# A change to a kernel

A Trainium2 kernel in Tile. Each change is traced through the code before it is run; then its result is given, and at the end why.

## The inputs

From the reference program:

~~~python
D_MODEL = 2048
BATCH = 1
SEQ = 256
DEPTH = 2
N_RET_HEADS = 8
RET_HEAD_DIM = 128
RET_WIDTH = N_RET_HEADS * RET_HEAD_DIM
N_MLA_HEADS = 8
MLA_NOPE_DIM = 128
MLA_ROPE_DIM = 64
MLA_QK_DIM = MLA_NOPE_DIM + MLA_ROPE_DIM
MLA_V_DIM = 128
MLA_Q_RANK = 512
MLA_KV_RANK = 512
MLA_WIDTH = N_MLA_HEADS * MLA_V_DIM
MIX_WIDTH_A = RET_WIDTH + MLA_WIDTH
SPLIT_A = (RET_WIDTH, 2 * RET_WIDTH, 3 * RET_WIDTH,
           3 * RET_WIDTH + MLA_Q_RANK,
           3 * RET_WIDTH + MLA_Q_RANK + MLA_KV_RANK,
           3 * RET_WIDTH + MLA_Q_RANK + MLA_KV_RANK + MLA_ROPE_DIM)
IN_WIDTH_A = SPLIT_A[-1] + MIX_WIDTH_A
CONV_WIDTH = D_MODEL
CONV_KERNEL = 31
IN_WIDTH_C = 3 * CONV_WIDTH
CHUNK = 128
Q_BLOCK = 128
ROPE_BASE = 10000.0
EPS = 1e-6
N_EVEN = (DEPTH + 1) // 2
N_ODD = DEPTH // 2
kernel_name = 'hybrid_retention_mla_conformer'
_drawn_inputs = setup_inputs
def setup_inputs(seed: int = 0) -> dict:
    key = jax.random.key(seed)
    ks = jax.random.split(key, 24)
    f32 = jnp.float32
    def nrm(k, shape, scale):
        return jax.random.normal(k, shape, f32) * scale
    def gain(k, shape):
        return 1.0 + 0.02 * jax.random.normal(k, shape, f32)
    x = jax.random.normal(ks[0], (BATCH, SEQ, D_MODEL), f32)
    offs = jax.random.randint(ks[1], (BATCH, 1), 0, 1024, dtype=jnp.int32)
    positions = offs + jnp.arange(SEQ, dtype=jnp.int32)[None, :]
    E, O = N_EVEN, N_ODD
    return {
        'x': x,
        'positions': positions,
        'a_norm_g': gain(ks[2], (E, D_MODEL)),
        'a_w_in': nrm(ks[3], (E, D_MODEL, IN_WIDTH_A), D_MODEL ** -0.5),
        'a_q_a_norm_g': gain(ks[4], (E, MLA_Q_RANK)),
        'a_w_q_b': nrm(ks[5], (E, MLA_Q_RANK, N_MLA_HEADS * MLA_QK_DIM), MLA_Q_RANK ** -0.5),
        'a_kv_a_norm_g': gain(ks[6], (E, MLA_KV_RANK)),
        'a_w_kv_b': nrm(ks[7], (E, MLA_KV_RANK, N_MLA_HEADS * (MLA_NOPE_DIM + MLA_V_DIM)), MLA_KV_RANK ** -0.5),
        'a_q_norm_g': gain(ks[8], (E, MLA_QK_DIM)),
        'a_k_norm_g': gain(ks[9], (E, MLA_QK_DIM)),
        'a_ret_norm_g': gain(ks[10], (E, RET_WIDTH)),
        'a_w_out': nrm(ks[11], (E, MIX_WIDTH_A, D_MODEL), MIX_WIDTH_A ** -0.5),
        'c_norm_g': gain(ks[12], (O, D_MODEL)),
        'c_w_in': nrm(ks[13], (O, D_MODEL, IN_WIDTH_C), D_MODEL ** -0.5),
        'c_conv_w': nrm(ks[14], (O, CONV_KERNEL, CONV_WIDTH), CONV_KERNEL ** -0.5),
        'c_conv_b': 0.02 * jax.random.normal(ks[15], (O, CONV_WIDTH), f32),
        'c_ln_g': gain(ks[16], (O, CONV_WIDTH)),
        'c_ln_b': 0.02 * jax.random.normal(ks[17], (O, CONV_WIDTH), f32),
        'c_w_out': nrm(ks[18], (O, CONV_WIDTH, D_MODEL), CONV_WIDTH ** -0.5),
    }
def setup_inputs(seed=0):
    import zlib
    import numpy as np
    out = dict(_drawn_inputs(seed))
    spreads = {}
    factors = {'a_norm_g': 3.225,
     'a_q_a_norm_g': 8.0,
     'a_kv_a_norm_g': 8.0,
     'a_q_norm_g': 8.0,
     'a_k_norm_g': 8.0,
     'a_ret_norm_g': 20.629,
     'c_norm_g': 6.096,
     'c_conv_b': 11.728,
     'c_ln_g': 26.868,
     'c_ln_b': 26.642}
    for name, (base, spread) in spreads.items():
        noise = np.random.default_rng([zlib.crc32(name.encode()), seed]).standard_normal(out[name].shape)
        drawn = base * np.exp(spread * noise) if base else spread * noise
        out[name] = __import__('jax').numpy.asarray(drawn.astype(out[name].dtype))
    for name, factor in factors.items():
        out[name] = (out[name] * factor).astype(out[name].dtype)
    return out
~~~

## The kernel

This version passes the check below. Parts that the changes do not touch are left out, as marked.

~~~python
from contextlib import ExitStack
import concourse.bass as bass
import concourse.bacc as bacc
import concourse.tile as tile
from concourse import mybir
F32 = mybir.dt.float32
F32R = mybir.dt.float32r
I32 = mybir.dt.int32
AF = mybir.ActivationFunctionType
ALU = mybir.AluOpType
AX = mybir.AxisListType
PSUM = bass.MemoryType.PSUM
P = 128
T = 256
D = 2048
KT = D // P
EPS = 1e-6
HEADS = 8
RKS = 4
NOPE = 128
ROPE = 64
QK = NOPE + ROPE
# ... lines 23 to 29 stand in the diff
C1 = 6.28125
C2 = 0.0019340515136718750
C3 = TWO_PI - C1 - C2
HALF_PI = 1.5707963267948966
PI_LO = 3.1415925
CA = dict(g=0, invp=16, sgn=17, inv=18)
CA_N = 18 + 32
CB = dict(qa=0, kva=4, ret=8, qn=16, kn=17, cg=18, cb=34, lg=50, lb=66, qr=82, kr=146, cw=210)
CB_1 = 210
CB_N = CB_1 + KT * TAPS
def body(ctx, tc, a):
    nc = tc.nc
    act = nc.scalar.activation
    V = nc.vector
    G = nc.gpsimd
    wpool = ctx.enter_context(tc.tile_pool(name="wpool", bufs=1))
    spool = ctx.enter_context(tc.tile_pool(name="spool", bufs=1))
    cpool = ctx.enter_context(tc.tile_pool(name="cpool", bufs=1))
    tpool = ctx.enter_context(tc.tile_pool(name="tpool", bufs=6))
    mpool = ctx.enter_context(tc.tile_pool(name="mpool", bufs=2))
    psm = ctx.enter_context(tc.tile_pool(name="psm", bufs=4, space=PSUM))
    psx = ctx.enter_context(tc.tile_pool(name="psx", bufs=4, space=PSUM))
    uid = [0]
    def nm(s):
        uid[0] += 1
        return f"{s}_{uid[0]}"
    def slot(i, dt=F32):
        return spool.tile([P, 2048], dt, tag=f"s{i}", name=nm(f"s{i}"))
    def tmp():
        return tpool.tile([P, 512], F32, tag="t", name=nm("t"))
    def small(n=16):
        return mpool.tile([P, n], F32, tag=f"m{n}", name=nm("m"), bufs=12)
    def mmps():
        return psm.tile([P, 512], F32, tag="mm", name=nm("mm"))
    def auxps():
        return psx.tile([P, 512], F32, tag="aux", name=nm("aux"))
    def ts(out, in0, s1, s2, op0, op1, eng=None):
        (eng or V).tensor_scalar(out=out, in0=in0, scalar1=s1, scalar2=s2, op0=op0, op1=op1)
    def tt(out, in0, in1, op, eng=None):
        (eng or V).tensor_tensor(out=out, in0=in0, in1=in1, op=op)
    def stt(out, in0, s, in1, op0, op1):
        V.scalar_tensor_tensor(out=out, in0=in0, scalar=s, in1=in1, op0=op0, op1=op1)
    def two(ap):
        return ap.rearrange("p (a t) -> p a t", a=2)
    def both(ap, n=2):
        return ap.unsqueeze(1).broadcast_to((ap.shape[0], n, ap.shape[1]))
    clock = [0]
    due = []
# ... lines 78 to 83 stand in the diff
            conv_on[0]()
        while True:
            ready = [e for e in due if e[0] <= clock[0] and e[2] is not None]
            if not ready:
                return
# ... lines 89 to 102 stand in the diff
            self.units.append((ap, eng))
            return len(self.units) - 1
        def dma_to(self, u):
            while self.dma_n < min(u + 1, len(self.units)):
# ... lines 107 to 114 stand in the diff
            u, h = divmod(i, 2)
            n = self.units[u][0].shape[1] // 2
            return u, h, n
        def hi_to(self, j):
            while self.hi_n < min(j + 1, 2 * len(self.units)):
                u, h, n = self.part(self.hi_n)
                if h == 0:
                    self.dma_to(u + 2)
                hi = wpool.tile([P, n], F32R, tag="whi", name=nm("whi"), bufs=5)
                act(hi[:, :], self.raw[u][:, h * n:(h + 1) * n], AF.Copy)
                self.hi[self.hi_n] = hi
                self.hi_n += 1
        def lo_to(self, j):
            while self.lo_n < min(j + 1, 2 * len(self.units)):
                u, h, n = self.part(self.lo_n)
                lo = wpool.tile([P, n], F32R, tag="wlo", name=nm("wlo"), bufs=4)
                tt(lo[:, :], self.raw[u][:, h * n:(h + 1) * n], self.hi[self.lo_n][:, :].bitcast(F32),
                   ALU.subtract, self.units[u][1])
                self.lo[self.lo_n] = lo
                self.lo_n += 1
        def half(self, u, h):
# ... lines 136 to 140 left out
    st = Stream()
# ... lines 142 to 144 left out
        mm(ps, lh, rh, start=start, stop=False, skip_group_check=True)
        mm(ps, lh, rl, start=False, stop=False, skip_group_check=True)
        mm(ps, ll, rh, start=False, stop=stop, skip_group_check=True)
    def rs_chain(out, src, dim):
        n = out.shape[1]
        pn = out.shape[0]
        def t():
            return tmp()[:pn, :n] if n > 16 else small()[:pn, :n]
        v = t()
        ts(v, src, 1.0 / dim, EPS, ALU.mult, ALU.add)
        y = t()
        act(y, v, AF.Ln)
        act(y, y, AF.Exp, scale=-0.5)
        q = t()
        stt(q, y, -0.5, y, ALU.mult, ALU.mult)
        tt(q, q, v, ALU.mult)
        stt(out, q, 1.5, y, ALU.add, ALU.mult)
    u_cq = [st.add(a["w_first"][u], V) for u in range(8)]
    u_ckv = [st.add(a["w_in"][i], V) for i in range(4)]
    u_rv = [[st.add(a["w_rv"][2 * c + h], V) for h in range(2)] for c in range(4)]
    u_qk, u_b = {}, {}
    for h in range(HEADS):
        u_qk[h] = [st.add(a["w_in"][4 + 2 * h + i], V) for i in range(2)]
        if h < 7:
            u_b[h] = st.add(a["w_qb"][h] if h < 3 else a["w_kvb"][(2, 3, 0, 1)[h - 3]], V)
    u_gate = [st.add(a["w_in"][20 + i], V) for i in range(16)]
    u_out = [st.add(a["w_out"][i], V) for i in range(16)]
    u_ab = [st.add(a["c_in"][i], G) for i in range(32)]
    u_cg = [st.add(a["c_in"][32 + i], G) for i in range(16)]
    u_co1 = [st.add(a["c_out1"][i], G) for i in range(8)]
    u_co2 = [st.add(a["c_out2"][i], G) for i in range(8)]
    ca = cpool.tile([P, CA_N], F32, name="ca")
    cb = cpool.tile([P, CB_N], F32, name="cb")
    ident = cpool.tile([P, P], F32, name="ident")
    amask = cpool.tile([P, T], F32, name="amask")
    ones = cpool.tile([P, P], F32, name="ones")
    posi = slot(11, I32)
    G.memset(ones[:, :], 1.0)
    nc.sync.dma_start(ca[:, :], a["ca"])
    xr = [slot(0), slot(1)]
    xh = [slot(2, F32R), slot(3, F32R)]
# ... lines 186 to 213 stand in the diff
    def token_cols(dst, acc, dim):
        ps = auxps()
        for t in range(2):
            nc.tensor.matmul(ps[:, t:t + 1], acc[:, t * P:(t + 1) * P], ones[:, 0:1], start=True, stop=True)
        rs_chain(dst, ps[:, 0:2], dim)
    def bcast_rs(dst, acc, dim):
        n = dst.shape[1]
        ps = auxps()
        nc.tensor.matmul(ps[:, :n], ones[:, :], acc, start=True, stop=True)
        rs_chain(dst, ps[:, :n], dim)
    def kgroup(units, ncols, nk, rhs, hook=None):
        banks = [mmps() for _ in range(ncols // 2)]
        total = len(units) * nk
        k = 0
        for u in units:
            for h in range(2):
                hi, lo = st.half(u, h)
                for i in range(nk // 2):
                    if hook:
                        hook(k)
                    for c in range(ncols):
                        o = (i * ncols + c) * P
                        mm3(banks[c // 2][:, (c % 2) * T:(c % 2 + 1) * T],
# ... lines 237 to 239 left out
        return banks
    def col(ps, u, rhs):
        for h in range(2):
            hi, lo = st.half(u, h)
# ... lines 244 to 246 left out
    def pair(us, rhs):
        ps = mmps()
        for c in range(2):
            col(ps[:, c * T:(c + 1) * T], us[c], rhs)
        return ps
    def xrhs(k):
        return kk(xh, k), kk(xl, k)
    ch = slot(7, F32R)
    cl = slot(8, F32R)
    rc = cpool.tile([P, 4], F32, name="rc")
    cosR, sinR = e0[:, 0:T], e0[:, T:2 * T]
    rt = e0[:, 512:1024].rearrange("p (w t s d) -> p w t s d", w=2, t=2, s=2)
    krope = e0[:, 1024:1152].rearrange("p (t d) -> p t d", t=2)
    kbase = e0[:, 1152:1280].rearrange("p (t d) -> p t d", t=2)
    x_split(0)
    st.hi_to(1)
    st.lo_to(1)
    x_split(1)
    st.hi_to(3)
    st.lo_to(2)
    def first_hook(k):
        if k % 2 == 0 and k // 2 + 2 < 8:
            x_split(k // 2 + 2)
    cq = kgroup(u_cq, 4, 2, xrhs, first_hook)
    craw = []
# ... lines 272 to 316 stand in the diff
            g = cb[:, CB["qr"] + 64 * w:CB["qr"] + 64 * w + 64]
            for t in range(2):
                c32, s32 = cos[:, T + 32 * t:T + 32 * t + 32], sin[:, T + 32 * t:T + 32 * t + 32]
# ... lines 320 to 338 stand in the diff
        for uh in range(2):
            for h in range(2):
                hi, lo = st.half(u_rv[c][uh], h)
                for i in range(4):
                    k = uh * 8 + h * 4 + i
                    w = slice(i * RVC, (i + 1) * RVC)
                    rh, rl = xrhs(k)
                    for t in range(2):
                        tk = slice(t * P, (t + 1) * P)
                        mm3(pst[t][:, :RVC], (rh[:, tk], rl[:, tk]), (hi[:, w], lo[:, w]), k == 0, k == KT - 1)
        for t in range(2):
            n = RVC if c < 3 else 208
            act(vret[:, t * 1024 + c * RVC:t * 1024 + c * RVC + n], pst[t][:, 0:n], AF.Copy, scale=Rt[:, t:t + 1])
            if c == 3:
                act(krope[:, t, :], pst[t][:, 208:272], AF.Copy, scale=Rt[:, t:t + 1])
    ksq = cpool.tile([P, 2], F32, name="ksq")
    for t in range(2):
        m = tmp()
        act(m[:, 128:192], krope[:, t, :], AF.Square, accum_out=ksq[:, t:t + 1])
        tt(m[:, 0:64], krope[:, t, :], rt[:, 1, t, 0, :], ALU.mult)
        tt(m[:, 64:96], krope[:, t, 32:64], rt[:, 1, t, 1, 0:32], ALU.mult)
        tt(m[:, 96:128], krope[:, t, 0:32], rt[:, 1, t, 1, 32:64], ALU.mult)
        tt(kbase[:, t, :], m[:, 0:64], m[:, 64:128], ALU.add)
    retn = slot(13)
    ring = slot(1)
    def ret_rope(h, ps):
        m1 = ring[:, (h % 2) * 512:(h % 2) * 512 + 512]
        m2 = tmp()
        tt(two(m1), two(ps[:, :]), both(cosR), ALU.mult)
        tt(two(m2[64:128, :]), two(ps[0:64, :]), both(sinR[0:64, :]), ALU.mult)
        tt(two(m2[0:64, :]), two(ps[64:128, :]), both(sinR[64:128, :]), ALU.mult)
        tt(m1, m1, m2[:, :], ALU.add)
        return m1
    def ret_scores(h, m1):
        sps = auxps()
# ... lines 374 to 376 left out
        tt(s[:, 0:T], sps[:, 0:T], dmask[:, h * T:(h + 1) * T], ALU.mult)
        tt(s[:, T:T + P], sps[:, T:T + P], dmask[:, h * T:h * T + P], ALU.mult)
        later(2, lambda: ret_out(h, s))
    rbank = [None]
    def ret_out(h, s):
        if h % 2 == 0:
            rbank[0] = auxps()
# ... lines 384 to 387 left out
        if h % 2 == 1:
            sqr = tmp()
            act(sqr[:, :], rps[:, :], AF.Square)
            later(1, lambda: ret_norm(h - 1, rps, sqr))
    def ret_norm(h0, rps, sqr):
        rr = tmp()
        bcast_rs(rr[:, :], sqr[:, :], P)
        for i in range(2):
            h = h0 + i
            stt(retn[:, h * T:(h + 1) * T], rps[:, i * T:(i + 1) * T], cb[:, CB["ret"] + h:CB["ret"] + h + 1],
                rr[:, i * T:(i + 1) * T], ALU.mult, ALU.mult)
    vm = slot(11)
    qkr = slot(12)
    qT = slot(14)
    kT = []
    rT = slot(6)
    def bproj(u, base):
        pst = [mmps(), mmps()]
        for h in range(2):
            hi, lo = st.half(u, h)
            for i in range(2):
                k = 2 * h + i
                w = slice(i * 512, (i + 1) * 512)
                for t in range(2):
                    sl = slice(base + k * T + t * P, base + k * T + (t + 1) * P)
                    mm3(pst[t][:, :], (ch[:, sl], cl[:, sl]), (hi[:, w], lo[:, w]), k == 0, k == 3)
        return pst
    def evac_tok(dst, off, pst, which):
        for t in range(2):
            o = t * 1024 + off if which != 2 else t * 512
            r = rc[:, 2 * (which == 1) + t:2 * (which == 1) + t + 1]
# ... lines 419 to 446 stand in the diff
            b3 = m2[:, :].rearrange("p (h d) -> p h d", h=8)
            tt(a3, o3, both(rt[:, 0, t, 0, :], 8), ALU.mult)
# ... lines 449 to 456 stand in the diff
            for t in range(2):
                o = t * 1024 + (2 * hp + i) * P
                nc.tensor.transpose(ps[:, i * T + t * P:i * T + (t + 1) * P], nope[:, o:o + P], ident[:, :])
        act(dst[:, hp * 512:(hp + 1) * 512], ps[:, :], AF.Copy, scale=cb[:, CB["qn"] + which:CB["qn"] + which + 1])
    def transpose_rope(which, pp):
        ps = auxps()
        for i in range(2):
            for t in range(2):
# ... lines 465 to 473 stand in the diff
            later(lag + 2, lambda pp=pp: transpose_rope(which, pp))
    nope = slot(0)
    for h in range(HEADS):
        m1 = ret_rope(h, pair(u_qk[h], xrhs))
        later(4, lambda h=h, m1=m1: ret_scores(h, m1))
        if h < 3:
            pst = bproj(u_b[h], 0)
            if h < 2:
# ... lines 482 to 488 stand in the diff
                evac_tok(vm, (h - 3) * 512, pst, 1)
            else:
                if h == 5:
                    nope = slot(0)
# ... lines 493 to 499 stand in the diff
        sps = auxps()
        rb = (h % 2) * 64
        ro = (h // 2) * T
        qn = qT[:, h * T:(h + 1) * T]
        kn = kT[0][:, h * T:(h + 1) * T]
        qr = rT[rb:rb + 64, ro:ro + T]
        kr = rT[rb:rb + 64, 1024 + ro:1024 + ro + T]
        mm = nc.tensor.matmul
        mm(sps[:, 0:P], qn[:, 0:P], kn[:, 0:P], start=True, stop=False)
        mm(sps[:, 0:P], qr[:, 0:P], kr[:, 0:P], start=False, stop=True)
        mm(sps[:, P:384], qn[:, P:T], kn, start=True, stop=False)
        mm(sps[:, P:384], qr[:, P:T], kr, start=False, stop=True)
        s = asl[0][:, (h % 3) * 384:(h % 3 + 1) * 384]
        mx = small()
        cols = [(0, P), (P, 384)]
        for t in range(2):
            c0, c1 = cols[t]
            V.tensor_tensor_reduce(out=s[:, c0:c1], in0=sps[:, c0:c1], in1=amask[:, T - (c1 - c0):T], scale=1.0, scalar=-3.0e38,
                                   op0=ALU.add, op1=ALU.max, accum_out=mx[:, t:t + 1])
        V.tensor_scalar(out=mx[:, 2:4], in0=mx[:, 0:2], scalar1=-SCALE, scalar2=None, op0=ALU.mult)
        for t in range(2):
            c0, c1 = cols[t]
            act(s[:, c0:c1], s[:, c0:c1], AF.Exp, bias=mx[:, 2 + t:3 + t], scale=SCALE, accum_out=mx[:, 4 + t:5 + t])
        later(1, lambda: att_scale(h, s, mx, cols))
    def att_scale(h, s, mx, cols):
        V.reciprocal(mx[:, 6:8], mx[:, 4:6])
        for t in range(2):
            c0, c1 = cols[t]
            V.tensor_scalar(out=s[:, c0:c1], in0=s[:, c0:c1], scalar1=mx[:, 6 + t:7 + t], scalar2=None, op0=ALU.mult)
        later(2, lambda: att_transpose(h, s))
    def att_transpose(h, s):
        pt = auxps()
        for i in range(3):
            nc.tensor.transpose(pt[:, i * P:(i + 1) * P], s[:, i * P:(i + 1) * P], ident[:, :])
        pT = asl[0][:, 1152 + (h % 2) * 384:1152 + (h % 2 + 1) * 384]
        act(pT, pt[:, 0:384], AF.Copy)
        later(1, lambda: att_out(h, pT))
    def att_out(h, pT):
        ops = auxps()
        nc.tensor.matmul(ops[:, 0:T], vm[:, h * P:(h + 1) * P], pT[:, 0:T], start=True, stop=False)
        nc.tensor.matmul(ops[:, P:T], vm[:, 1024 + h * P:1024 + (h + 1) * P], pT[:, T:384], start=False, stop=True)
# ... lines 541 to 586 stand in the diff
    yl = [slot(4, F32R), slot(5, F32R)]
    nh = [slot(6, F32R), slot(1, F32R)]
    nl = []
    e1 = cpool.tile([P, 1280], F32, tag="e", name="e1")
    acc = e1[:, 0:512]
    R1 = cpool.tile([P, T], F32, tag="R", name="R1")
    def cg(k):
        return cb[:, CB["cg"] + k:CB["cg"] + k + 1]
    for j in range(8):
        ps = pair(u_out[2 * j:2 * j + 2], mrhs)
        o = (j % 4) * 512
        xs = x1[j // 4][:, o:o + 512]
        tt(xs, ps[:, :], xs, ALU.add)
        for i in range(2):
            k = 2 * j + i
            act(kk(yh, k), kk(x1, k), AF.Copy, scale=cg(k))
            stt(kk(yl, k), kk(x1, k), cg(k), kk(yh, k).bitcast(F32), ALU.mult, ALU.subtract)
        if j == 0:
            act(acc, xs, AF.Square)
        else:
            m = tmp()
            act(m[:, :], xs, AF.Square)
            tt(acc, acc, m[:, :], ALU.add)
    tt(acc[:, 0:T], acc[:, 0:T], acc[:, T:512], ALU.add)
# ... lines 611 to 625 stand in the diff
        return kk(nh, k), kk(nl, k)
    UP = TAPS - 1 + T
    upt = [slot(13), slot(9), slot(10)]
    def upad(c, lo, n):
        o = (c % 7) * UP + lo
        return upt[c // 7][:, o:o + n]
# ... lines 632 to 647 stand in the diff
    def ds(q):
# ... lines 649 to 673 stand in the diff
        tt(s2[:, 0:T], s2[:, 0:T], s2[:, T:512], ALU.add)
        later(2, norm_conv)
    def norm_conv():
        lps = auxps()
        nc.tensor.matmul(lps[:, 0:T], ones[:, :], s1[:, 0:T], start=True, stop=True)
        nc.tensor.matmul(lps[:, T:512], ones[:, :], s2[:, 0:T], start=True, stop=True)
        mu = tmp()
        V.tensor_scalar(out=mu[:, 0:T], in0=lps[:, 0:T], scalar1=1.0 / D, scalar2=None, op0=ALU.mult)
        m = tmp()
        tt(m[:, 0:T], mu[:, 0:T], mu[:, 0:T], ALU.mult)
        stt(m[:, 0:T], m[:, 0:T], -float(D), lps[:, T:512], ALU.mult, ALU.add)
        ls = cpool.tile([P, T], F32, tag="R", name="ls")
        rs_chain(ls[:, :], m[:, 0:T], D)
        zh.extend([slot(4, F32R), slot(5, F32R)])
        zl.extend([slot(9, F32R), slot(10, F32R)])
        for j in range(8):
            z_todo.append(lambda j=j: z_pair(j, mu, ls))
        z_run()
    gates = [0]
    z_todo = []
    def z_run():
        while z_todo and 8 - len(z_todo) < gates[0]:
            z_todo.pop(0)()
    def z_pair(j, mu, ls):
        o = (j % 4) * 512
        d = ds(j)
        tt(two(d), two(d), both(mu[:, 0:T]), ALU.subtract)
        tt(two(d), two(d), both(ls[:, :]), ALU.mult)
        for i in range(2):
            k = 2 * j + i
            act(kk(dd, k), kk(dd, k), AF.Silu, bias=cb[:, CB["lb"] + k:CB["lb"] + k + 1],
                scale=cb[:, CB["lg"] + k:CB["lg"] + k + 1])
# ... lines 706 to 725 stand in the diff
        act(sg[:, T:512], sg[:, T:512], AF.Sigmoid)
        tt(upad(c, TAPS - 1, T), sg[:, 0:T], sg[:, T:512], ALU.mult)
        conv_add(c)
    def glu(c, ps):
        sg = tmp()
        act(sg[:, 0:T], ps[:, T:512], AF.Sigmoid)
        def f():
            tt(upad(c, TAPS - 1, T), ps[:, 0:T], sg[:, 0:T], ALU.mult)
# ... lines 734 to 756 stand in the diff
    for j in range(8):
        ps = pair(u_cg[2 * j:2 * j + 2], nrhs)
        o = (j % 4) * 512
# ... lines 760 to 768 stand in the diff
        for i in range(n):
            w = 512 // n
            o = (j % 4) * 512 + i * w
            xs = x1[j // 4][:, o:o + w]
            tt(xs, ps[:, i * w:(i + 1) * w], xs, ALU.add)
            nc.sync.dma_start(a["out"][:, j * 512 + i * w:j * 512 + (i + 1) * w], xs)
    banks = kgroup(u_co1, 8, 2, zrhs)
    for j in range(4):
        store(j, banks[j], 1)
    for c in range(8):
        ps = mmps()
        col(ps[:, 0:T], u_co2[c], zrhs)
        xs = x1[1][:, c * T:(c + 1) * T]
        tt(xs, ps[:, 0:T], xs, ALU.add)
        nc.sync.dma_start(a["out"][:, 2048 + c * T:2048 + (c + 1) * T], xs)
def layout(i):
    import numpy as np
    f = np.float32
    A = lambda n: np.asarray(i[n])
    o = {}
# ... lines 789 to 801 left out
    pos = A("positions")[0]
    o["pos"] = np.concatenate([np.broadcast_to(pos[None, :], (P, T)), pos.reshape(2, P).T], 1)
    w = A("a_w_in")[0]
    rq, rk, rv, cq, ckv, kr, gate = np.split(w, [1024, 2048, 3072, 3584, 4096, 4160], axis=1)
    o["w_first"] = kmaj(cq, 2)
    qk = np.stack([rq.reshape(D, HEADS, P), rk.reshape(D, HEADS, P)], 2).reshape(D, -1)
    o["w_in"] = colt(np.concatenate([ckv, qk, gate], 1))
    o["w_rv"] = chunks(np.concatenate([rv, kr], 1), RVC).reshape(4, P, 2, -1).transpose(0, 2, 1, 3).reshape(8, P, -1)
    qb = A("a_w_q_b")[0].reshape(512, HEADS, QK)
    qb = np.concatenate([qb[:, :, :NOPE].reshape(512, -1), qb[:, :, NOPE:].reshape(512, -1)], 1)
    o["w_qb"] = chunks(qb, 512).reshape(3, P, -1)
    kvb = A("a_w_kv_b")[0].reshape(512, HEADS, 2 * P)
# ... lines 814 to 817 left out
    ca_, cb_, cg_ = np.split(cw, 3, axis=1)
# ... lines 819 to 832 left out
    cwt = A("c_conv_w")[0].T.reshape(KT, P, TAPS).transpose(1, 0, 2).reshape(P, -1)
    o["cb"] = np.concatenate([feat(A("a_q_a_norm_g")[0]), feat(A("a_kv_a_norm_g")[0]), feat(A("a_ret_norm_g")[0]),
                              qn[:P, None], kn[:P, None], feat(A("c_norm_g")[0]), feat(A("c_conv_b")[0]),
                              feat(A("c_ln_g")[0]), feat(A("c_ln_b")[0]), rows(qn[P:]), rows(kn[P:]), cwt], 1)
    o["ident"] = np.eye(P, dtype=f)
    tri = np.where(np.arange(P)[None, :] <= np.arange(P)[:, None], 0.0, -1e30).astype(f)
    o["amask"] = np.concatenate([np.zeros((P, P), f), tri], 1)
    lg = np.log1p(-(2.0 ** (-5.0 - np.arange(HEADS))))
    rel = (np.arange(T)[None, :] - np.arange(P)[:, None]).astype(np.float64)
    dm = np.where(rel >= 0, np.exp(lg[:, None, None] * np.maximum(rel, 0.0)[None]), 0.0) * P ** -0.5
    o["dmask"] = dm.transpose(1, 0, 2).reshape(P, -1).astype(f)
# ... lines 844 to 863 left out
~~~

## The check

Each version is built for the chip and then run in the instruction-level simulator with its race detector on. The run must end, and the outputs must be finite and agree with the reference within bounds. A version can fail by a data race, a semaphore race, a deadlock, NaN or inf, wrong values, a read of memory that it has not written, or a refusal by the build. The simulator fills memory that was never written with NaN and refuses most reads of bytes that still belong to an earlier tile. Tile gives a tile its slot at its first write; tiles of one tag take their slots in the order in which the code first writes them, while other ready work may be reordered; a deadlock over slots is found when the kernel is built. The race detector takes semaphore waits and drains, with what follows from them, as order. Queue order serves between TensorE's matmuls and transposes, except in the row-tile case below; on another engine it does not order a compute instruction's write after an earlier compute instruction's read, whatever the distance. It also counts as data races, when nothing orders them, two engines on one PSUM bank and 32-partition quadrant, reads included; two matmuls from different row tiles of one tiling mode into one bank and quadrant; and two Pool instructions in which different Q7 cores both read or both write the same 16 partitions, the cores being counted from each operand's start partition. A wait on an engine's compute instruction covers its earlier compute instructions. Most reads of SBUF or PSUM bytes last written under another tensor's name are refused, padding included.

## Change 1, to the kernel above

~~~diff
--- before.py
+++ after.py
@@ -23,7 +23,8 @@
 SCALE = QK ** -0.5
 TAPS = 31
 RVC = 272
-TAP_RATE = 6.4
+TAP_US = 0.4
+TICK_US = 2.6
 ENG = {mybir.EngineType.PE, mybir.EngineType.Activation, mybir.EngineType.DVE}
 MAGIC = 12582912.0
 TWO_PI = 6.283185307179586
@@ -78,6 +79,7 @@
     def later(n, fn):
         due.append((clock[0] + n, len(due), fn))
     conv_on = [None]
+    lanes = [[], []]
     def tick():
         clock[0] += 1
         if conv_on[0]:
@@ -89,14 +91,18 @@
             e = min(ready, key=lambda e: e[:2])
             due[e[1]] = (e[0], e[1], None)
             e[2]()
+    def seq(start, steps, per=1):
+        for i, f in enumerate(steps):
+            later(start + i // per, f)
     def flush():
-        while any(e[2] is not None for e in due):
+        while any(e[2] is not None for e in due) or any(lanes):
             tick()
     class Stream:
         def __init__(self):
             self.units = []
             self.raw = {}
             self.hi = {}
+            self.before = {}
             self.lo = {}
             self.dma_n = self.hi_n = self.lo_n = 0
         def add(self, ap, eng):
@@ -107,8 +113,14 @@
                 i = self.dma_n
                 ap = self.units[i][0]
                 n = ap.shape[1]
+                for f in self.before.get(i, ()):
+                    f()
                 r = wpool.tile([P, n], F32, tag="raw", name=nm("raw"), bufs=3)
-                nc.sync.dma_start(r[:, :], ap)
+                if i == 0:
+                    nc.sync.dma_start(r[:, 0:n // 2], ap[:, 0:n // 2])
+                    nc.sync.dma_start(r[:, n // 2:n], ap[:, n // 2:n])
+                else:
+                    nc.sync.dma_start(r[:, :], ap)
                 self.raw[i] = r
                 self.dma_n += 1
         def part(self, i):
@@ -186,28 +198,42 @@
     xl = [slot(4, F32R), slot(5, F32R)]
     def kk(tiles, k):
         return tiles[k // 8][:, (k % 8) * T:(k % 8 + 1) * T]
+    dmask = slot(10)
+    def x_load(q):
+        nc.sync.dma_start(xr[q // 4][:, (q % 4) * 512:(q % 4 + 1) * 512], a["x"][:, q * 512:(q + 1) * 512])
+    def consts(what):
+        if what == 0:
+            nc.sync.dma_start(posi[:, 0:T + 2], a["pos"])
+            nc.sync.dma_start(cb[:, 0:CB_1], a["cb"][:, 0:CB_1])
+        elif what == 1:
+            nc.sync.dma_start(dmask[:, :], a["dmask"])
+        elif what == 2:
+            nc.sync.dma_start(ident[:, :], a["ident"])
+            nc.sync.dma_start(amask[:, :], a["amask"])
+        else:
+            nc.sync.dma_start(cb[:, CB_1:CB_N], a["cb"][:, CB_1:CB_N])
     for q in range(8):
-        nc.sync.dma_start(xr[q // 4][:, (q % 4) * 512:(q % 4 + 1) * 512], a["x"][:, q * 512:(q + 1) * 512])
-        if 0 < q < 4:
-            st.dma_to(q - 1)
-    dmask = slot(10)
-    G.dma_start(posi[:, 0:T + 2], a["pos"])
-    G.dma_start(cb[:, 0:CB_1], a["cb"][:, 0:CB_1])
+        st.before[u_cq[q]] = [lambda q=q: x_load(q)]
+    st.before[u_ckv[0]] = [lambda: consts(0)]
+    st.before[u_rv[2][0]] = [lambda: consts(1)]
+    st.before[u_rv[3][0]] = [lambda: consts(2)]
+    st.before[u_rv[3][1]] = [lambda: consts(3)]
+    nc.scalar.preload_act_table_set("silu_and_others")
+    sq = slot(6)
     def x_split(q):
+        st.dma_to(q)
         for k in range(2 * q, 2 * q + 2):
             g = ca[:, k:k + 1]
             act(kk(xh, k), kk(xr, k), AF.Copy, scale=g)
             stt(kk(xl, k), kk(xr, k), g, kk(xh, k).bitcast(F32), ALU.mult, ALU.subtract)
-    sq = slot(6)
-    for q in range(8):
         xq = xr[q // 4][:, (q % 4) * 512:(q % 4 + 1) * 512]
         if q == 0:
             tt(sq[:, 0:512], xq, xq, ALU.mult, G)
         else:
             tt(sq[:, 512:1024], xq, xq, ALU.mult, G)
             tt(sq[:, 0:512], sq[:, 0:512], sq[:, 512:1024], ALU.add, G)
-    tt(sq[:, 0:256], sq[:, 0:256], sq[:, 256:512], ALU.add, G)
-    G.dma_start(ident[:, :], a["ident"])
+        if q == 7:
+            tt(sq[:, 0:256], sq[:, 0:256], sq[:, 256:512], ALU.add, G)
     R = cpool.tile([P, T], F32, tag="R", name="R")
     e0 = cpool.tile([P, 1280], F32, tag="e", name="e0")
     Rt = cpool.tile([P, 2], F32, name="Rt")
@@ -272,45 +298,57 @@
     def latent(banks, which):
         base = 1024 * which
         c = craw[0]
-        for b in range(2):
-            tt(two(c[:, base + 512 * b:base + 512 * b + 512]), two(banks[b][:, :]), both(R[:, :]), ALU.mult)
-        s = tmp()
-        s2 = tmp()
-        act(s[:, :], c[:, base:base + 512], AF.Square)
-        act(s2[:, :], c[:, base + 512:base + 1024], AF.Square)
-        tt(s[:, :], s[:, :], s2[:, :], ALU.add)
-        tt(s[:, 0:T], s[:, 0:T], s[:, T:512], ALU.add)
-        later(3, lambda: token_cols(rc[:, 2 * which:2 * which + 2], s, 512))
-        for i in range(4):
+        sums = []
+        def scale():
+            for b in range(2):
+                tt(two(c[:, base + 512 * b:base + 512 * b + 512]), two(banks[b][:, :]), both(R[:, :]), ALU.mult)
+        def squares():
+            s = tmp()
+            s2 = tmp()
+            act(s[:, :], c[:, base:base + 512], AF.Square)
+            act(s2[:, :], c[:, base + 512:base + 1024], AF.Square)
+            sums.extend([s, s2])
+        def add():
+            s, s2 = sums
+            tt(s[:, :], s[:, :], s2[:, :], ALU.add)
+            tt(s[:, 0:T], s[:, 0:T], s[:, T:512], ALU.add)
+        def split(i):
             g = cb[:, CB["qa"] + 4 * which + i:CB["qa"] + 4 * which + i + 1]
             sl = slice(base + i * T, base + (i + 1) * T)
             act(ch[:, sl], c[:, sl], AF.Copy, scale=g)
             stt(cl[:, sl], c[:, sl], g, ch[:, sl].bitcast(F32), ALU.mult, ALU.subtract)
-    def angles():
-        ang = slot(13)
+        steps = [scale, squares, add] + [lambda i=i: (split(i), split(i + 1)) for i in (0, 2)]
+        seq(0, steps)
+        later(6, lambda: token_cols(rc[:, 2 * which:2 * which + 2], sums[0], 512))
+    NA = T + 64
+    ang = slot(13)
+    n_ = ang[:, 2 * NA:4 * NA]
+    red = ang[:, 4 * NA:6 * NA]
+    def angle_a():
         posf = tmp()
         V.tensor_copy(posf[:, 0:T + 2], posi[:, 0:T + 2])
         V.tensor_scalar(out=ang[:, 0:T], in0=posf[:, 0:T], scalar1=ca[:, CA["invp"]:CA["invp"] + 1], scalar2=None, op0=ALU.mult)
         for t in range(2):
             V.tensor_scalar(out=ang[:, T + 32 * t:T + 32 * t + 32], in0=ca[:, CA["inv"]:CA["inv"] + 32],
                             scalar1=posf[:, T + t:T + t + 1], scalar2=None, op0=ALU.mult)
-        NA = T + 64
-        n_ = ang[:, 2 * NA:4 * NA]
-        red = ang[:, 4 * NA:6 * NA]
+    def angle_b():
         ts(n_[:, 0:NA], ang[:, 0:NA], 1.0 / TWO_PI, MAGIC, ALU.mult, ALU.add)
         ts(n_[:, NA:2 * NA], ang[:, 0:NA], 1.0 / TWO_PI, 0.25, ALU.mult, ALU.add)
         V.tensor_scalar(out=n_[:, NA:2 * NA], in0=n_[:, NA:2 * NA], scalar1=MAGIC, scalar2=None, op0=ALU.add)
         V.tensor_scalar(out=n_, in0=n_, scalar1=MAGIC, scalar2=None, op0=ALU.subtract)
+    def angle_c():
         for i in range(2):
             stt(red[:, i * NA:(i + 1) * NA], n_[:, i * NA:(i + 1) * NA], -C1, ang[:, 0:NA], ALU.mult, ALU.add)
+    def angle_d():
         stt(red, n_, -C2, red, ALU.mult, ALU.add)
         stt(red, n_, -C3, red, ALU.mult, ALU.add)
+    def angle_e():
         V.tensor_scalar(out=red[:, NA:2 * NA], in0=red[:, NA:2 * NA], scalar1=HALF_PI, scalar2=None, op0=ALU.add)
         ts(red, red, PI_LO, -PI_LO, ALU.min, ALU.max)
         act(red, red, AF.Sin)
         nc.scalar.preload_act_table_set("natural_log_exp_and_others")
-        return red[:, 0:NA], red[:, NA:2 * NA]
-    def rope_tables(sin, cos):
+    sin, cos = red[:, 0:NA], red[:, NA:2 * NA]
+    def rope_tables():
         tt(cosR, cos[:, 0:T], R[:, :], ALU.mult)
         stt(sinR, sin[:, 0:T], ca[:, CA["sgn"]:CA["sgn"] + 1], R[:, :], ALU.mult, ALU.mult)
         for w in range(2):
@@ -320,19 +358,16 @@
                 tt(two(rt[:, w, t, 0, :]), two(g), both(c32), ALU.mult)
                 stt(rt[:, w, t, 1, 0:32], g[:, 32:64], -1.0, s32, ALU.mult, ALU.mult)
                 tt(rt[:, w, t, 1, 32:64], g[:, 0:32], s32, ALU.mult)
-    sincos = angles()
     def norm_x():
         bcast_rs(R[:, :], sq[:, 0:T], D)
         token_cols(Rt[:, :], sq, D)
         craw.append(slot(6))
         latent(cq, 0)
-        rope_tables(*sincos)
     later(2, norm_x)
+    seq(12, [angle_a, angle_b, angle_c, angle_d, angle_e])
+    later(19, rope_tables)
     ckv = [pair(u_ckv[0:2], xrhs), pair(u_ckv[2:4], xrhs)]
     latent(ckv, 1)
-    G.dma_start(dmask[:, :], a["dmask"])
-    G.dma_start(amask[:, :], a["amask"])
-    G.dma_start(cb[:, CB_1:CB_N], a["cb"][:, CB_1:CB_N])
     vret = slot(9)
     for c in range(4):
         pst = [mmps(), mmps()]
@@ -419,28 +454,35 @@
             act(dst[:, o:o + 512], pst[t][:, :], AF.Copy, scale=r)
     def head_norm(which, t, nope):
         n0 = nope[:, t * 1024:(t + 1) * 1024]
+        out = qkr[:, 1024 * which + t * 512:1024 * which + (t + 1) * 512]
+        o3 = out.rearrange("p (h d) -> p h d", h=8)
         ssum = small()
-        for b in range(2):
-            m = tmp()
-            act(m[:, :], n0[:, b * 512:(b + 1) * 512], AF.Square)
-            V.tensor_reduce(out=ssum[:, 4 * b:4 * b + 4], in_=m[:, :].rearrange("p (h d) -> p h d", h=4), axis=AX.X, op=ALU.add)
-        if which == 0:
-            m = tmp()
-            act(m[:, :], qkr[:, t * 512:(t + 1) * 512], AF.Square)
-            V.tensor_reduce(out=ssum[:, 8:16], in_=m[:, :].rearrange("p (h d) -> p h d", h=8), axis=AX.X, op=ALU.add)
-            tt(ssum[:, 0:8], ssum[:, 0:8], ssum[:, 8:16], ALU.add)
-        else:
-            V.tensor_scalar(out=ssum[:, 0:8], in0=ssum[:, 0:8], scalar1=ksq[:, t:t + 1], scalar2=None, op0=ALU.add)
         r = small()
-        rs_chain(r[:, 0:8], ssum[:, 0:8], QK)
         def per_head(ap, n):
             return ap.unsqueeze(2).broadcast_to((P, 8, n))
-        n3 = n0.rearrange("p (h d) -> p h d", h=8)
-        tt(n3, n3, per_head(r[:, 0:8], NOPE), ALU.mult)
-        out = qkr[:, 1024 * which + t * 512:1024 * which + (t + 1) * 512]
-        o3 = out.rearrange("p (h d) -> p h d", h=8)
-        if which == 0:
-            tt(o3, o3, per_head(r[:, 0:8], ROPE), ALU.mult)
+        def sums():
+            for b in range(2):
+                m = tmp()
+                act(m[:, :], n0[:, b * 512:(b + 1) * 512], AF.Square)
+                V.tensor_reduce(out=ssum[:, 4 * b:4 * b + 4], in_=m[:, :].rearrange("p (h d) -> p h d", h=4), axis=AX.X, op=ALU.add)
+            if which == 0:
+                m = tmp()
+                act(m[:, :], out, AF.Square)
+                V.tensor_reduce(out=ssum[:, 8:16], in_=m[:, :].rearrange("p (h d) -> p h d", h=8), axis=AX.X, op=ALU.add)
+        def chain():
+            if which == 0:
+                tt(ssum[:, 0:8], ssum[:, 0:8], ssum[:, 8:16], ALU.add)
+            else:
+                V.tensor_scalar(out=ssum[:, 0:8], in0=ssum[:, 0:8], scalar1=ksq[:, t:t + 1], scalar2=None, op0=ALU.add)
+            rs_chain(r[:, 0:8], ssum[:, 0:8], QK)
+        def scale():
+            n3 = n0.rearrange("p (h d) -> p h d", h=8)
+            tt(n3, n3, per_head(r[:, 0:8], NOPE), ALU.mult)
+            if which == 0:
+                tt(o3, o3, per_head(r[:, 0:8], ROPE), ALU.mult)
+            else:
+                tt(o3, both(kbase[:, t, :], 8), per_head(r[:, 0:8], ROPE), ALU.mult)
+        def rotate():
             m1 = tmp()
             m2 = tmp()
             a3 = m1[:, :].rearrange("p (h d) -> p h d", h=8)
@@ -449,8 +491,7 @@
             tt(b3[:, :, 0:32], o3[:, :, 32:64], both(rt[:, 0, t, 1, 0:32], 8), ALU.mult)
             tt(b3[:, :, 32:64], o3[:, :, 0:32], both(rt[:, 0, t, 1, 32:64], 8), ALU.mult)
             tt(out, m1[:, :], m2[:, :], ALU.add)
-        else:
-            tt(o3, both(kbase[:, t, :], 8), per_head(r[:, 0:8], ROPE), ALU.mult)
+        return [sums, chain, scale] + ([rotate] if which == 0 else [])
     def transpose_nope(which, dst, nope, hp):
         ps = auxps()
         for i in range(2):
@@ -465,9 +506,10 @@
                 o = 1024 * which + t * 512 + (2 * pp + i) * P
                 nc.tensor.transpose(ps[:, i * T + t * P:i * T + (t + 1) * P], qkr[:, o:o + P], ident[:, :])
         act(rT[:, 1024 * which + pp * 512:1024 * which + (pp + 1) * 512], ps[:, :], AF.Copy)
-    def heads_to_features(which, dst, nope, lag):
-        for t in range(2):
-            head_norm(which, t, nope)
+    def heads_to_features(which, dst, nope):
+        steps = [f for t in range(2) for f in head_norm(which, t, nope)]
+        seq(1, steps)
+        lag = 2 + len(steps)
         for hp in range(4):
             later(lag + hp // 2, lambda hp=hp: transpose_nope(which, dst, nope, hp))
         for pp in range(2):
@@ -482,7 +524,7 @@
                 evac_tok(nope, h * 512, pst, 0)
             else:
                 evac_tok(qkr, 0, pst, 2)
-                heads_to_features(0, qT, nope, 5)
+                heads_to_features(0, qT, nope)
         elif h < 7:
             pst = bproj(u_b[h], 1024)
             if h < 5:
@@ -493,7 +535,7 @@
                 evac_tok(nope, (h - 5) * 512, pst, 1)
                 if h == 6:
                     kT.append(slot(7))
-                    heads_to_features(1, kT[0], nope, 5)
+                    heads_to_features(1, kT[0], nope)
     att = []
     asl = []
     def att_scores(h):
@@ -541,46 +583,53 @@
         if h == 0:
             att.append(slot(1))
         act(att[0][:, h * T:(h + 1) * T], ops[:, 0:T], AF.Copy)
+    ATT0 = 8
+    LAST = ATT0 + 2 * HEADS - 1
     def att_start():
         asl.append(slot(10))
         for h in range(HEADS):
             later(2 * h, lambda h=h: att_scores(h))
+        later(2 * HEADS - 1, mix_start)
         later(2 * HEADS + 3, att_end)
     gt = [slot(0), slot(8)]
     mh, ml, x1 = [], [], []
-    ready = [0, False]
+    state = dict(gates=0, limit=0, mixed=0)
+    def mix_start():
+        mh.append(slot(9, F32R))
+        ml.append(slot(12, F32R))
+        nc.scalar.preload_act_table_set("silu_and_others")
+        state["limit"] = 4
+        mix_next()
     def att_end():
-        mh.extend([slot(9, F32R), slot(10, F32R)])
-        ml.extend([slot(12, F32R), slot(7, F32R)])
+        mh.append(slot(10, F32R))
+        ml.append(slot(7, F32R))
         x1.extend([slot(14), slot(11)])
         for i in range(2):
             G.dma_start(x1[i][:, :], a["x"][:, i * 2048:(i + 1) * 2048])
-        nc.scalar.preload_act_table_set("silu_and_others")
-        ready[1] = True
-        mix_to(ready[0])
-    mixed = [0]
-    def mix_to(n):
-        while mixed[0] < n:
-            j = mixed[0]
-            mixed[0] += 1
-            src = retn if j < 4 else att[0]
-            o = (j % 4) * 512
-            m = tmp()
-            g = gt[j // 4][:, o:o + 512]
-            act(g, g, AF.Silu)
-            tt(m[:, :], src[:, o:o + 512], g, ALU.mult)
-            act(mh[j // 4][:, o:o + 512], m[:, :], AF.Copy)
-            tt(ml[j // 4][:, o:o + 512], m[:, :], mh[j // 4][:, o:o + 512].bitcast(F32), ALU.subtract)
-    later(7, att_start)
+        state["limit"] = 8
+    def mix_next():
+        j = state["mixed"]
+        if j < min(state["limit"], state["gates"]):
+            state["mixed"] += 1
+            mix(j)
+        if j < 7:
+            later(1, mix_next)
+    def mix(j):
+        src = retn if j < 4 else att[0]
+        o = (j % 4) * 512
+        m = tmp()
+        g = gt[j // 4][:, o:o + 512]
+        act(g, g, AF.Silu)
+        tt(m[:, :], src[:, o:o + 512], g, ALU.mult)
+        act(mh[j // 4][:, o:o + 512], m[:, :], AF.Copy)
+        tt(ml[j // 4][:, o:o + 512], m[:, :], mh[j // 4][:, o:o + 512].bitcast(F32), ALU.subtract)
+    later(ATT0, att_start)
     for j in range(8):
         ps = pair(u_gate[2 * j:2 * j + 2], xrhs)
         o = (j % 4) * 512
         tt(two(gt[j // 4][:, o:o + 512]), two(ps[:, :]), both(R[:, :]), ALU.mult)
-        ready[0] = j + 1
-        if ready[1]:
-            mix_to(j + 1)
+        state["gates"] = j + 1
     flush()
-    mix_to(8)
     def mrhs(k):
         return kk(mh, k), kk(ml, k)
     yh = [slot(2, F32R), slot(3, F32R)]
@@ -611,15 +660,17 @@
     def norm_x1():
         bcast_rs(R1[:, :], acc[:, 0:T], D)
         nl.extend([slot(12, F32R), slot(7, F32R)])
-        for j in range(8):
-            o = (j % 4) * 512
-            m = tmp()
-            tt(two(m[:, :]), two(x1[j // 4][:, o:o + 512]), both(R1[:, :]), ALU.mult)
-            for i in range(2):
-                k = 2 * j + i
-                mk = m[:, i * T:(i + 1) * T]
-                act(kk(nh, k), mk, AF.Copy, scale=cg(k))
-                stt(kk(nl, k), mk, cg(k), kk(nh, k).bitcast(F32), ALU.mult, ALU.subtract)
+        seq(1, [lambda j=j: norm_split(j) for j in range(8)], 2)
+    def norm_split(j):
+        o = (j % 4) * 512
+        m = tmp()
+        tt(two(m[:, :]), two(x1[j // 4][:, o:o + 512]), both(R1[:, :]), ALU.mult)
+        for i in range(2):
+            k = 2 * j + i
+            mk = m[:, i * T:(i + 1) * T]
+            act(kk(nh, k), mk, AF.Copy, scale=cg(k))
+            stt(kk(nl, k), mk, cg(k), kk(nh, k).bitcast(F32), ALU.mult, ALU.subtract)
+        spend(1.42)
     def yrhs(k):
         return kk(yh, k), kk(yl, k)
     def nrhs(k):
@@ -632,16 +683,32 @@
     for c in range(16):
         G.memset(upad(c, 0, TAPS - 1), 0.0)
     dd = [slot(0), slot(8)]
-    ops_q = []
-    def conv_ops(c, ps, o):
-        d = ps[:, o:o + T]
+    accs = {}
+    budget = [0.0]
+    def spend(us):
+        budget[0] -= us
+    def conv_ops(c):
+        p, i = divmod(c, 2)
         w = CB["cw"] + c * TAPS
+        def d():
+            return accs[p][:, i * T:(i + 1) * T]
         def init():
-            act(d, upad(c, TAPS - 1, T), AF.Identity, bias=cb[:, CB["cb"] + c:CB["cb"] + c + 1],
+            act(d(), upad(c, TAPS - 1, T), AF.Identity, bias=cb[:, CB["cb"] + c:CB["cb"] + c + 1],
                 scale=cb[:, w + TAPS - 1:w + TAPS])
         def tap(i):
-            return lambda: stt(d, upad(c, i, T), cb[:, w + i:w + i + 1], d, ALU.mult, ALU.add)
-        return [init] + [tap(i) for i in range(TAPS - 1)]
+            return lambda: stt(d(), upad(c, i, T), cb[:, w + i:w + i + 1], d(), ALU.mult, ALU.add)
+        return [init] + [tap(i) for i in range(TAPS - 1)] + ([lambda: conv_fin(p)] if i else [])
+    turn = [0]
+    def drain():
+        while budget[0] > 0 and any(lanes):
+            k = turn[0] if lanes[turn[0]] else 1 - turn[0]
+            turn[0] = 1 - k
+            op = lanes[k].pop(0)
+            op()
+            spend(TAP_US)
+    def pace():
+        budget[0] = min(budget[0] + TICK_US, TICK_US)
+        drain()
     K = e1[:, 1024:1280]
     s1 = e1[:, 0:512]
     s2 = e1[:, 512:1024]
@@ -649,25 +716,34 @@
         return dd[q // 4][:, (q % 4) * 512:(q % 4) * 512 + 512]
     def centre(q, src):
         tt(two(ds(q)), two(src), both(K), ALU.subtract)
+        spend(0.62)
+        later(2, lambda: centre_sq(q))
+    def centre_sq(q):
         if q == 0:
-            V.tensor_copy(s1, ds(q))
             act(s2, ds(q), AF.Square)
+            later(1, lambda: V.tensor_copy(s1, ds(q)))
         else:
             m = tmp()
             act(m[:, :], ds(q), AF.Square)
-            tt(s1, s1, ds(q), ALU.add)
-            tt(s2, s2, m[:, :], ALU.add)
+            later(1, lambda: centre_add(q, m))
+    def centre_add(q, m):
+        tt(s1, s1, ds(q), ALU.add)
+        tt(s2, s2, m[:, :], ALU.add)
+        spend(1.24)
+        if q == 7:
+            norm_sums()
     def shift():
         m = tmp()
         tt(m[:, :], ds(0), ds(1), ALU.add)
         tt(m[:, 0:T], m[:, 0:T], m[:, T:512], ALU.add)
+        spend(0.97)
         def f():
             kps = auxps()
             nc.tensor.matmul(kps[:, 0:T], ones[:, :], m[:, 0:T], start=True, stop=True)
             V.tensor_scalar(out=K, in0=kps[:, 0:T], scalar1=1.0 / 512, scalar2=None, op0=ALU.mult)
             centre(0, ds(0))
             centre(1, ds(1))
-        later(2, f)
+        later(3, f)
     zh, zl = [], []
     def norm_sums():
         tt(s1[:, 0:T], s1[:, 0:T], s1[:, T:512], ALU.add)
@@ -706,20 +782,14 @@
         tt(d, d, cgt[j // 4][:, o:o + 512], ALU.mult)
         act(zh[j // 4][:, o:o + 512], d, AF.Copy)
         tt(zl[j // 4][:, o:o + 512], d, zh[j // 4][:, o:o + 512].bitcast(F32), ALU.subtract)
-    def conv_fin(p, ps):
-        def f():
-            if p < 2:
-                act(ds(p), ps[:, :], AF.Copy)
-                if p == 1:
-                    shift()
-            else:
-                centre(p, ps[:, :])
-                if p == 7:
-                    later(0, norm_sums)
-        return f
-    def drain(n):
-        for _ in range(min(n, len(ops_q))):
-            ops_q.pop(0)()
+    def conv_fin(p):
+        ps = accs[p]
+        if p < 2:
+            later(1, lambda: act(ds(p), ps[:, :], AF.Copy))
+            if p == 1:
+                later(2, shift)
+        else:
+            centre(p, ps[:, :])
     def glu_late(c, ps):
         sg = tmp()
         tt(two(sg[:, :]), two(ps[:, :]), both(R1[:, :]), ALU.mult)
@@ -734,23 +804,16 @@
             conv_add(c)
         later(1, f)
     def conv_add(c):
-        if c % 2 == 1:
-            cps = auxps()
-            for z in zip(conv_ops(c - 1, cps, 0), conv_ops(c, cps, T)):
-                ops_q.extend(z)
-            ops_q.append(conv_fin(c // 2, cps))
+        if c % 2 == 0:
+            accs[c // 2] = auxps()
+        lanes[c % 2].extend(conv_ops(c))
+        spend(0.36)
     later(2, norm_x1)
-    owed = [0.0]
-    def pace():
-        owed[0] = owed[0] + TAP_RATE if ops_q else 0.0
-        n = int(owed[0])
-        owed[0] -= n
-        drain(n)
     conv_on[0] = pace
     for c in range(16):
         ps = pair(u_ab[2 * c:2 * c + 2], yrhs if c < 2 else nrhs)
         if c < 2:
-            later(2, lambda c=c, ps=ps: glu_late(c, ps))
+            later(2 - c, lambda c=c, ps=ps: glu_late(c, ps))
         else:
             glu(c, ps)
     cgt = [slot(2), slot(3)]
@@ -760,9 +823,8 @@
         act(cgt[j // 4][:, o:o + 512], ps[:, :], AF.Silu)
         gates[0] = j + 1
         z_run()
+    flush()
     conv_on[0] = None
-    drain(len(ops_q))
-    flush()
     def zrhs(k):
         return kk(zh, k), kk(zl, k)
     def store(j, ps, n):
~~~

### Trace

1. The hunks in order.
 - Constants: `TAP_RATE` becomes `TAP_US` and `TICK_US`. `lanes` and `seq` are added, and `flush` now also waits for the lanes.
 - Stream: `before` callbacks run ahead of a unit's DMA, and unit 0 is loaded in two halves.
 - Prologue: x, `pos`, `cb`, `dmask`, `ident` and `amask` now load on the sync queue through `before`. The squares for `sq` (slot 6) move into `x_split`.
 - `latent` and the angles (slot 13) are cut into steps, and `rope_tables` moves to tick 19.
 - `head_norm` returns steps, and `heads_to_features` sets `lag = 2 + len(steps)`.
 - Mixing: `mix_to` becomes a self-rescheduling `mix_next` (mh in slots 9, 10; ml in slots 12, 7). The closing `mix_to(8)` is removed.
 - `norm_x1` is cut into steps, conv taps go through two lanes into `accs` (psx banks), `centre` is split, and `flush()` replaces the final drain.

2. How many ticks does a pair take? The body of `half` is left out, so constants are used. A half of a `col` is 8 k-tiles times 3 matmuls of 256 columns. The Trainium skill's TensorE page gives 262 warm cycles for 256 columns, about 0.109 us, so 24 of them take 2.6 us. That equals `TICK_US = 2.6`, so one `half` is one tick and a pair is 4 ticks. A second test: `heads_to_features(1, ...)` at h = 6 has 6 steps, so lag is 8 and its last `transpose_rope` is due at +11. Head 7's pair takes 4 ticks, so that is tick 7 of the gate loop, just ahead of `ATT0 = 8`. With 2 ticks per pair it would land at 9, after `att_scores(0)` reads rT. Four ticks per pair fits both.

3. Prologue: are x and the constants there before use? `x_split(q)` calls `st.dma_to(q)`, and unit q's `before` issues `x_load(q)` first. `consts(0)` fires with unit 8, asked for by `dma_to(u + 2)` while unit 6 is processed, ahead of `split` and of `angle_a` at tick 12. `dmask` comes with unit 16, ahead of the retention heads. `ident` and `amask` come with unit 18, and the conv weights with unit 19. Those loads precede their readers in code, and Tile supplies the semaphores.

4. `latent` and rope tables. Let H be the clock after cq. `norm_x` runs at H+2 and writes R, then reads sq for Rt before craw takes slot 6. The cq scale is due in that same tick. cq and ckv use 2 + 2 mm banks of 4. The ckv scale is due at H+8 and releases its banks on the first later tick. `rope_tables` at H+19 precedes the end of the rv loop (8 + 16 = 24 ticks), so `rt` exists before kbase is formed. It closes.

5. Query heads: from h = 2, 8 steps give lag 10, with the nope transposes at +10 and +11. The new `nope = slot(0)` is first written at the end of head 5, 18 ticks later. The old readers are emitted first.

6. Conv lanes: can `conv_fin(p)` run before lane 0 ends channel 2p? It is lane 1's 32nd op. Lane 0 receives its channel earlier and the two alternate, so lane 0 has done its 31. Can `centre(2)` come before K? With the spends counted, lane 0 gets c=0 at tick 6 and lane 1 gets c=1 at tick 9. About 25 ops run per 4 ticks, and `conv_fin(1)` falls near tick 30 with about 45 ops left in lane 0. The next fin is therefore about 10 ticks off, while K is written at +5. Live aux banks stay at two accs, one awaiting its copy, and kps: 4 of 4 at most.

7. Mixing. Let G0 be the clock at the gate loop. `later(ATT0, att_start)` runs at G0+8. `later(2 * HEADS - 1, mix_start)` is due G0+23 and `att_end` is due G0+27. The last attention head is scored at G0+22, scaled at 23, transposed at 25 and written to att at 26, ahead of `att_end`. Slots 9 and 12 have lost their readers (vret, qkr) by G0+23.

8. Does the chain in `mix_next` reach all eight parts? Gates are set by `state["gates"] = j + 1` after each pair: gates = 5 after tick 20, 6 after 24, 7 after 28, 8 after 32.
 - Tick 23: `mix_start` sets limit 4, j = 0, min(4, 5) = 4, so `mix(0)`.
 - Ticks 24, 25, 26: mix(1), mix(2), mix(3).
 - Tick 27: `att_end` has the smaller index in `due`, so it runs first and the limit is 8. j = 4 < 6, so `mix(4)`.
 - Tick 28: gates is still 6, 5 < 6, so `mix(5)`.
 - Tick 29: gates is 7, 6 < 7, so `mix(6)`. The local j is 6, so `later(1, mix_next)`.
 - Tick 30: j = 7, min(8, 7) = 7, and `7 < 7` is false, so nothing is mixed. Then `if j < 7:` is false as well, so nothing is rescheduled.

9. Does anything call it again? Gates becomes 8 only after tick 32. `flush()` runs only what is in `due` and the lanes, and there is no `mix_next` in either. The old `mix_to(8)` after `flush()` is deleted, and the gate loop no longer calls a mixer. So `mix(7)` is never emitted.

10. Who then writes `mh[1][:, 1536:2048]` and `ml[1][:, 1536:2048]`? Only `mix` writes these tiles. mh[1] is slot 10, whose columns 1536 to 1919 were last written as `asl[0]` (pT occupies 1152 to 1919) and the rest as dmask. ml[1] is slot 7, last written as kT. The first `pair(u_out[0:2], mrhs)` walks every k, and k = 14 and 15 read exactly these columns. That is a read of bytes written under another tensor's name, refused before any value is compared.

11. Weighing: the prologue, latent, head and conv steps close. The lost eighth mix is certain on every schedule, since it follows from trace-time counters, and it is met at the first output projection. The one assumption is 4 ticks per pair, supported by two counts in step 2. The forecast is a refused read of stale bytes in mh/ml.

Verdict before the run: it reads memory that it has not written, or goes out of bounds (chance of passing: 6 in 100).

### Result

The version read memory that it had not written, or went out of bounds.

~~~text
RuntimeError: Attempt to read data for sbuf tensor s10_511_3825 (id: 429) accessed memory that's potentially conflicting with
  - s10_419_3056 (line 58, 
~~~

## Trying a fix

Steps 8 to 10 found this: `s10_511_3825` is likely `mh[1]`, and `s10_419_3056` likely `asl[0]`, whose bytes remain because `mix(7)` was never emitted. The message is cut after `line 58,`. Rescheduling must depend on parts mixed, not on the part examined.

~~~diff
--- before.py
+++ after.py
@@ -613,5 +613,5 @@
             state["mixed"] += 1
             mix(j)
-        if j < 7:
+        if state["mixed"] < 8:
             later(1, mix_next)
     def mix(j):
~~~

A waiting `mix_next` now returns each tick until `mixed` is 8. The gate loop leaves `gates` at 8, `att_end` leaves `limit` at 8, so `flush()` emits `mix(7)` before the output projection and then ends. The patch adds no slot or bank. The remaining risk is a later fault that the refused read hid: `centre(2)` ahead of K. Recounting the lanes leaves several ticks there. Chance of passing: 85 in 100.

The patched version passed the check.

The pass confirms the patched stop condition: `flush()` now drives the eighth mix, and the outputs agree with the reference. The patch cures the fault and adds no instruction beyond the eighth mix, since a waiting call that only reschedules itself emits none. The later risk did not appear. The tick numbers and bank counts are not confirmed by the pass, and the patched version was not run on a chip.

## Why change 1 failed

The rule: a step that reschedules itself must stop on work done, unless a later call does what it leaves. `mix_next` stopped on the index it had looked at, even where the gate was not yet ready. The earlier kernel was protected by the gate loop's own `mix_to(j + 1)`, which mixed the last parts once `ready[1]` was set; the closing `mix_to(8)` after `flush()` stood behind it for anything left. By the code, a chip would multiply leftover attention, mask and key data into the output, so its results would be wrong too (not run).

The trace in hindsight. The forecast was right by the right cause: steps 8 and 9 decided it, and step 10 named the bytes. The second test of step 2 is false. "its last `transpose_rope` is due at +11": `later(lag + 2, ...)` with lag 8 gives +10. "that is tick 7 of the gate loop" becomes 6. "With 2 ticks per pair it would land at 9, after `att_scores(0)` reads rT": it would land at 8, with an earlier index, so ahead of it. That second test therefore supports nothing, so step 11's "supported by two counts in step 2" is false too, and before the run four ticks per pair rested on the `TICK_US` match and the left-out `half`. The failure itself rules out 2 ticks per pair: the gate loop would then end at G0+16, before `mix_start` at G0+23, every gate would be ready, and no mix would be lost. Step 6's "about 45 ops left" and "4 of 4 at most" are estimates. The failing run stopped at a read that comes before the code of step 6, but the patched version differs only in the stop condition and passed with that code run to the end, so the conclusion of step 6 holds though its counts stay unconfirmed.

To carry over. When a loop becomes a self-rescheduling step and its final catch-up call is removed, run its stop condition at the trip where the work is not yet ready: stopping must depend on work done, not on the index looked at.
